# Sample-query broadcast in the even mixer: four partition groups and four PSUM banks instead of one group and two banks

A Trainium2 kernel in raw Bass, reviewed for correctness before it was run.

## The reference

~~~python
import jax, jax.numpy as jnp
from jax import lax
import numpy as np
D_MODEL = 1024
BATCH = 1
SEQ = 512
DEPTH = 2
DEC_BATCH = 8
DEC_SEQ = 1
PAST_LEN = 1024
PAGE_SIZE = 128
HEAD_DIM = 64
N_FOX_HEADS = 8
N_RET_HEADS = 8
FOX_WIDTH = N_FOX_HEADS * HEAD_DIM
RET_WIDTH = N_RET_HEADS * HEAD_DIM
EVEN_IN = 3 * FOX_WIDTH + N_FOX_HEADS + 4 * RET_WIDTH
CONV_WIDTH = 3
D_FF = 2816
Q_BLOCK = 128
RET_CHUNK = 128
RET_ANGLE_BASE = 10000.0
N_EVEN = (DEPTH + 1) // 2
N_ODD = DEPTH // 2
N_MOD = 9
DEEPNORM_ALPHA = (2.0 * DEPTH) ** 0.25
DEEPNORM_BETA = (8.0 * DEPTH) ** -0.25
LN_EPS = 1e-5
GN_EPS = 1e-6
kernel_name = "fox_retnet_shortconv_macaron_deepnorm_adaln_step"
def _layernorm(x, g, b):
    xf = x.astype(jnp.float32)
    mu = jnp.mean(xf, axis=-1, keepdims=True)
    var = jnp.mean(jnp.square(xf - mu), axis=-1, keepdims=True)
    return ((xf - mu) * lax.rsqrt(var + LN_EPS) * g + b).astype(x.dtype)
def _head_norm(o):
    of = o.astype(jnp.float32)
    mu = jnp.mean(of, axis=-1, keepdims=True)
    var = jnp.mean(jnp.square(of - mu), axis=-1, keepdims=True)
    return (of - mu) * lax.rsqrt(var + GN_EPS)
def _swiglu(h, w_in, w_out):
    a, b = jnp.split(h @ w_in, 2, axis=-1)
    return (jax.nn.silu(a) * b) @ w_out
def _rotary(x, pos):
    half = x.shape[-1] // 2
    inv = 1.0 / (RET_ANGLE_BASE ** jnp.linspace(0.0, 1.0, half, dtype=jnp.float32))
    ang = pos.astype(jnp.float32)[:, None] * inv[None, :]
    cos = jnp.cos(ang)[None, :, None, :]
    sin = jnp.sin(ang)[None, :, None, :]
    x1 = x[..., :half].astype(jnp.float32)
    x2 = x[..., half:].astype(jnp.float32)
    return jnp.concatenate([x1 * cos - x2 * sin, x1 * sin + x2 * cos], axis=-1).astype(x.dtype)
def _fox_attend(q, cq, qpos, k, ck, kpos, v):
    s = jnp.einsum('bqhd,bkhd->bhqk', q, k).astype(jnp.float32) * (HEAD_DIM ** -0.5)
    s = s + (jnp.transpose(cq, (0, 2, 1))[:, :, :, None] - jnp.transpose(ck, (0, 2, 1))[:, :, None, :])
    mask = kpos[None, :] <= qpos[:, None]
    s = jnp.where(mask[None, None], s, -jnp.inf)
    p = jax.nn.softmax(s, axis=-1)
    return jnp.einsum('bhqk,bkhd->bqhd', p.astype(v.dtype), v)
def _fox_prompt(q, k, v, logf):
    B, T, H, d = q.shape
    c = jnp.cumsum(logf.astype(jnp.float32), axis=1)
    nb = T // Q_BLOCK
    qb = q.reshape(B, nb, Q_BLOCK, H, d).transpose(1, 0, 2, 3, 4)
    cb = c.reshape(B, nb, Q_BLOCK, H).transpose(1, 0, 2, 3)
    pb = jnp.arange(T, dtype=jnp.int32).reshape(nb, Q_BLOCK)
    kpos = jnp.arange(T, dtype=jnp.int32)
    out = lax.map(lambda a: _fox_attend(a[0], a[1], a[2], k, c, kpos, v), (qb, cb, pb))
    return out.transpose(1, 0, 2, 3, 4).reshape(B, T, H, d)
def _fox_sample(q, k, v, logf, k_past, v_past, logf_past):
    P = k_past.shape[1]
    L = q.shape[1]
    k_all = jnp.concatenate([k_past.astype(k.dtype), k], axis=1)
    v_all = jnp.concatenate([v_past.astype(v.dtype), v], axis=1)
    c_all = jnp.cumsum(jnp.concatenate([logf_past.astype(jnp.float32), logf.astype(jnp.float32)], axis=1), axis=1)
    qpos = P + jnp.arange(L, dtype=jnp.int32)
    kpos = jnp.arange(P + L, dtype=jnp.int32)
    return _fox_attend(q, c_all[:, P:], qpos, k_all, c_all, kpos, v_all)
def _ret_log_decay():
    return jnp.log(1.0 - 2.0 ** (-5.0 - jnp.arange(N_RET_HEADS, dtype=jnp.float32)))
def _ret_chunk(S, q, k, v, lg):
    L = q.shape[1]
    i = jnp.arange(L, dtype=jnp.float32)
    diff = i[:, None] - i[None, :]
    dmask = jnp.where(diff[None] >= 0, jnp.exp(jnp.maximum(diff, 0.0)[None] * lg[:, None, None]), 0.0)
    qf = q.astype(jnp.float32)
    kf = k.astype(jnp.float32)
    vf = v.astype(jnp.float32)
    qk = jnp.einsum('bihd,bjhd->bhij', qf, kf) * dmask[None]
    inner = jnp.einsum('bhij,bjhe->bihe', qk, vf)
    cross = jnp.einsum('bihd,bhde->bihe', qf, S) * jnp.exp((i + 1.0)[:, None] * lg[None, :])[None, :, :, None]
    kd = kf * jnp.exp((L - 1.0 - i)[:, None] * lg[None, :])[None, :, :, None]
    S_new = jnp.exp(L * lg)[None, :, None, None] * S + jnp.einsum('bjhd,bjhe->bhde', kd, vf)
    return S_new, inner + cross
def _ret_scan(q, k, v, S0):
    B, T, H, _ = q.shape
    lg = _ret_log_decay()
    S0 = S0.astype(jnp.float32)
    if T % RET_CHUNK != 0:
        return _ret_chunk(S0, q, k, v, lg)
    n = T // RET_CHUNK
    def to_chunks(a):
        return a.reshape(B, n, RET_CHUNK, H, a.shape[-1]).swapaxes(0, 1)
    S, o = lax.scan(lambda s, a: _ret_chunk(s, a[0], a[1], a[2], lg), S0, (to_chunks(q), to_chunks(k), to_chunks(v)))
    return S, o.swapaxes(0, 1).reshape(B, T, H, -1)
def _even_mixer(h, pos, w_in, b_f, w_out, fox_past, S0):
    B, T, _ = h.shape
    F, R, Hf = FOX_WIDTH, RET_WIDTH, N_FOX_HEADS
    split_at = [F, 2 * F, 3 * F, 3 * F + Hf, 3 * F + Hf + R, 3 * F + Hf + 2 * R, 3 * F + Hf + 3 * R]
    qf, kf, vf, fg, qr, kr, vr, gr = jnp.split(h @ w_in, split_at, axis=-1)
    def heads(a):
        return a.reshape(B, T, -1, HEAD_DIM)
    qf, kf, vf = heads(qf), heads(kf), heads(vf)
    logf = jax.nn.log_sigmoid((fg + b_f).astype(jnp.float32))
    if fox_past is None:
        of = _fox_prompt(qf, kf, vf, logf)
    else:
        of = _fox_sample(qf, kf, vf, logf, fox_past[0], fox_past[1], fox_past[2])
    qr = _rotary(heads(qr), pos)
    kr = _rotary(heads(kr), pos) * (HEAD_DIM ** -0.5)
    S, orr = _ret_scan(qr, kr, heads(vr), S0)
    yr = jax.nn.silu(gr) * _head_norm(orr).reshape(B, T, R).astype(h.dtype)
    y = jnp.concatenate([of.reshape(B, T, F).astype(h.dtype), yr], axis=-1) @ w_out
    return y, kf, vf, logf, S
def _odd_mixer(h, w_in, conv_w, w_out, buf):
    T = h.shape[1]
    b_gate, c_gate, u = jnp.split(h @ w_in, 3, axis=-1)
    u = c_gate * u
    up = jnp.concatenate([buf.astype(u.dtype), u], axis=1)
    z = conv_w[0] * up[:, 0:T]
    for j in range(1, CONV_WIDTH):
        z = z + conv_w[j] * up[:, j:j + T]
    y = (b_gate * z) @ w_out
    return y, up[:, -(CONV_WIDTH - 1):]
def _trunk(x, c, pos, fox_cache, ret_state, conv_state, page_table, w_ada, b_ada, w_ffn_in, w_ffn_out,
           ln_g, ln_b, w_in_even, b_forget, w_out_even, w_in_odd, conv_w, w_out_odd):
    B = x.shape[0]
    ks, vs, lfs, Ss, convs = [], [], [], [], []
    for l in range(DEPTH):
        mods = (jax.nn.silu(c) @ w_ada[l] + b_ada[l]).reshape(B, 1, N_MOD, D_MODEL)
        sh, sc, g = mods[:, :, 0], mods[:, :, 1], mods[:, :, 2]
        f = _swiglu(x * (1.0 + sc) + sh, w_ffn_in[l, 0], w_ffn_out[l, 0])
        x = _layernorm(DEEPNORM_ALPHA * x + 0.5 * g * f, ln_g[l, 0], ln_b[l, 0])
        sh, sc, g = mods[:, :, 3], mods[:, :, 4], mods[:, :, 5]
        h = x * (1.0 + sc) + sh
        if l % 2 == 0:
            e = l // 2
            if fox_cache is None:
                fox_past = None
                s0 = jnp.zeros((B, N_RET_HEADS, HEAD_DIM, HEAD_DIM), jnp.float32)
            else:
                k_pool, v_pool, lf_pool = fox_cache
                fox_past = (k_pool[e][page_table].reshape(B, -1, N_FOX_HEADS, HEAD_DIM),
                            v_pool[e][page_table].reshape(B, -1, N_FOX_HEADS, HEAD_DIM),
                            lf_pool[e][page_table].reshape(B, -1, N_FOX_HEADS))
                s0 = ret_state[e]
            y, kn, vn, lfn, Sn = _even_mixer(h, pos, w_in_even[e], b_forget[e], w_out_even[e], fox_past, s0)
            ks.append(kn)
            vs.append(vn)
            lfs.append(lfn)
            Ss.append(Sn)
        else:
            o = l // 2
            buf = jnp.zeros((B, CONV_WIDTH - 1, D_MODEL), x.dtype) if conv_state is None else conv_state[o]
            y, nbuf = _odd_mixer(h, w_in_odd[o], conv_w[o], w_out_odd[o], buf)
            convs.append(nbuf)
        x = _layernorm(DEEPNORM_ALPHA * x + g * y, ln_g[l, 1], ln_b[l, 1])
        sh, sc, g = mods[:, :, 6], mods[:, :, 7], mods[:, :, 8]
        f = _swiglu(x * (1.0 + sc) + sh, w_ffn_in[l, 1], w_ffn_out[l, 1])
        x = _layernorm(DEEPNORM_ALPHA * x + 0.5 * g * f, ln_g[l, 2], ln_b[l, 2])
    return x, jnp.stack(ks), jnp.stack(vs), jnp.stack(lfs), jnp.stack(Ss), jnp.stack(convs)
def setup_inputs(seed: int = 0) -> dict:
    key = jax.random.key(seed)
    k = jax.random.split(key, 24)
    def nrm(kk, shape, scale):
        return jax.random.normal(kk, shape, jnp.float32) * scale
    n_pages = PAST_LEN // PAGE_SIZE
    used = DEC_BATCH * n_pages
    n_phys = used + max(1, used // 4)
    page_table = jax.random.permutation(k[0], n_phys)[:used].reshape(DEC_BATCH, n_pages).astype(jnp.int32)
    d = D_MODEL
    return {
        "x_prompt": nrm(k[1], (BATCH, SEQ, d), 1.0),
        "x_sample": nrm(k[2], (DEC_BATCH, DEC_SEQ, d), 1.0),
        "cache_k": nrm(k[3], (N_EVEN, n_phys, PAGE_SIZE, N_FOX_HEADS, HEAD_DIM), 1.0),
        "cache_v": nrm(k[4], (N_EVEN, n_phys, PAGE_SIZE, N_FOX_HEADS, HEAD_DIM), 1.0),
        "cache_logf": jax.nn.log_sigmoid(3.0 + nrm(k[5], (N_EVEN, n_phys, PAGE_SIZE, N_FOX_HEADS), 1.0)),
        "state_ret": nrm(k[6], (N_EVEN, DEC_BATCH, N_RET_HEADS, HEAD_DIM, HEAD_DIM), 0.5),
        "state_conv": nrm(k[7], (N_ODD, DEC_BATCH, CONV_WIDTH - 1, d), 1.0),
        "page_table": page_table,
        "c_prompt": nrm(k[8], (BATCH, d), 1.0),
        "c_sample": nrm(k[9], (DEC_BATCH, d), 1.0),
        "w_ada": nrm(k[10], (DEPTH, d, N_MOD * d), 0.5 * d ** -0.5),
        "b_ada": nrm(k[11], (DEPTH, N_MOD * d), 0.01),
        "w_ffn_in": nrm(k[12], (DEPTH, 2, d, 2 * D_FF), d ** -0.5),
        "w_ffn_out": nrm(k[13], (DEPTH, 2, D_FF, d), DEEPNORM_BETA * D_FF ** -0.5),
        "ln_g": 1.0 + nrm(k[14], (DEPTH, 3, d), 0.01),
        "ln_b": nrm(k[15], (DEPTH, 3, d), 0.01),
        "w_in_even": nrm(k[16], (N_EVEN, d, EVEN_IN), d ** -0.5),
        "b_forget": 3.0 + nrm(k[17], (N_EVEN, N_FOX_HEADS), 0.5),
        "w_out_even": nrm(k[18], (N_EVEN, d, d), DEEPNORM_BETA * d ** -0.5),
        "w_in_odd": nrm(k[19], (N_ODD, d, 3 * d), d ** -0.5),
        "conv_w": nrm(k[20], (N_ODD, CONV_WIDTH, d), CONV_WIDTH ** -0.5),
        "w_out_odd": nrm(k[21], (N_ODD, d, d), DEEPNORM_BETA * d ** -0.5),
    }
def reference(x_prompt, x_sample, cache_k, cache_v, cache_logf, state_ret, state_conv, page_table,
              c_prompt, c_sample, w_ada, b_ada, w_ffn_in, w_ffn_out, ln_g, ln_b,
              w_in_even, b_forget, w_out_even, w_in_odd, conv_w, w_out_odd):
    pos_prompt = jnp.arange(x_prompt.shape[1], dtype=jnp.int32)
    pos_sample = PAST_LEN + jnp.arange(x_sample.shape[1], dtype=jnp.int32)
    y_prompt, k_p, v_p, lf_p, ret_p, conv_p = _trunk(
        x_prompt, c_prompt, pos_prompt, None, None, None, None,
        w_ada, b_ada, w_ffn_in, w_ffn_out, ln_g, ln_b,
        w_in_even, b_forget, w_out_even, w_in_odd, conv_w, w_out_odd)
    y_sample, k_s, v_s, lf_s, ret_s, conv_s = _trunk(
        x_sample, c_sample, pos_sample, (cache_k, cache_v, cache_logf), state_ret, state_conv, page_table,
        w_ada, b_ada, w_ffn_in, w_ffn_out, ln_g, ln_b,
        w_in_even, b_forget, w_out_even, w_in_odd, conv_w, w_out_odd)
    return (y_prompt, y_sample, k_p, v_p, lf_p, ret_p, conv_p, k_s, v_s, lf_s, ret_s, conv_s)
_drawn_inputs = setup_inputs
def setup_inputs(seed=0):
    import zlib
    import numpy as np
    out = dict(_drawn_inputs(seed))
    spreads = {}
    factors = {'cache_k': 3.452, 'cache_logf': 23.76}
    for name, (base, spread) in spreads.items():
        noise = np.random.default_rng([zlib.crc32(name.encode()), seed]).standard_normal(out[name].shape)
        drawn = base * np.exp(spread * noise) if base else spread * noise
        out[name] = __import__('jax').numpy.asarray(drawn.astype(out[name].dtype))
    for name, factor in factors.items():
        out[name] = (out[name] * factor).astype(out[name].dtype)
    return out
~~~

## The kernel before

This version passed the check below.

Parts that the change does not touch are left out, as marked.

~~~python
import concourse.bass as bass
from concourse import mybir
from contextlib import ExitStack
import numpy as np
D = 1024
KT = D // 128
SEQ = 512
NS = 8
HP, HS = SEQ // 2, NS // 2
HT = HP + HS
NTOK = SEQ + NS
DFF = 2816
FT = DFF // 128
FH = FT // 2
NSUB = 6
MT = 3 * KT
ALPHA = 4.0 ** 0.25
LN_EPS = 1e-5
GN_EPS = 1e-6
NH = 8
HD = 64
FOXW = NH * HD
PAGE = 128
NPG = 8
QSCALE = HD ** -0.5
SQUARES_WITH = {4: (0, 1), 5: (2, 3), 6: (4, 5, 6), 7: (7,)}
LAG = 4
CENTRE = 1
MODULATE_AT = 6
NADA = 3
ADA_W = 256
GROUPS = MT * 128 // ADA_W
GATE_GROUP = 2 * D // ADA_W
PIECES = {2: ((0, 1), (2,), (3, 4), (5,)), 1: ((0, 1, 2), (3, 4, 5))}
FFN = (0, 2, 3, 5)
EVEN, ODD = 1, 4
CH_IN = {0: 2 * FT, 1: 28, 2: 2 * FT, 3: 2 * FT, 4: 24, 5: 2 * FT}
CH_OUT = {0: 2 * KT, 1: KT, 2: 2 * KT, 3: 2 * KT, 4: KT, 5: 2 * KT}
def chunks_before(n, second=False):
    return sum(CH_IN[i] + CH_OUT[i] for i in range(n)) + (CH_IN[n] if second else 0)
def mod_steps_before(n):
    return 4 + 7 * (n - 1) if n else 0
def ffns_before(n):
    return sum(1 for i in FFN if i < n)
def host_tables():
    p = np.arange(128)
    f = np.float32
    ident = np.eye(128, dtype=f)
    ones = np.ones((128, 128), f)
    sel = np.zeros((128, 8, 128), f)
    for r in range(8):
        sel[r, r, :] = 1
    delta = np.zeros((128, 8, 8), f)
    for r in range(8):
        delta[r::32, r, :] = 1
    lg = np.log(f(1.0) - f(2.0) ** (f(-5.0) - np.arange(NH, dtype=f))).astype(f)
    gdec = np.zeros((128, 4), f)
    for m in range(4):
        gdec[:64, m] = np.exp(lg[2 * m])
        gdec[64:, m] = np.exp(lg[2 * m + 1])
    tail = np.zeros((128, 4, 8), f)
    for j in range(4):
        for h in range(8):
            tail[:, j, h] = np.exp((f(SEQ - 1.0) - (128 * j + p).astype(f)) * lg[h])
    heads = np.zeros((128, 544), f)
    for m in range(4):
        heads[:64, m * 8 + 2 * m] = heads[64:, m * 8 + 2 * m + 1] = 1.0 / HD
        heads[2 * m, 32 + m * 128:32 + m * 128 + 64] = heads[2 * m + 1, 32 + m * 128 + 64:32 + m * 128 + 128] = 1
    bd = np.zeros((128, 128), f)
    bd[:64, :64] = bd[64:, 64:] = 1.0 / HD
    unit = np.zeros((128, 8, 8), f)
    unit[:, np.arange(8), np.arange(8)] = 1
    two_parts = np.zeros((128, 9), f)
    two_parts[np.arange(18), np.arange(18) % 9] = 1
    res = np.concatenate([ident, ones, ones / D, p[:, None].astype(f), gdec, tail.reshape(128, 32),
                          delta.reshape(128, 64), sel.reshape(128, 1024), bd, unit.reshape(128, 64), two_parts], axis=1)
    tri = np.zeros((128, 896), f)
    tri[np.arange(896)[None, :] - 384 >= p[:, None]] = 1
# ... lines 79 to 86 left out
    cos = np.tile(np.cos(ang), (4, 1)).astype(f)
# ... lines 88 to 91 left out
    for h in range(NH):
        decay[h] = np.where(diff >= 0, np.exp(np.maximum(diff, 0).astype(f) * lg[h]), f(0))
    return res.astype(f), even.astype(f), decay, heads
def build_step(nc, a, out, last=NSUB):
    F32 = mybir.dt.float32
    F32R = mybir.dt.float32r
    I32 = mybir.dt.int32
    ALU = mybir.AluOpType
    ACT = mybir.ActivationFunctionType
    AX = mybir.AxisListType.X
    n_phys = a["cache_k"].shape[1]
    ctx = ExitStack()
    with ctx:
# ... lines 105 to 117 left out
        def sem(name):
            return ctx.enter_context(nc.semaphore(name))
        x = new("x", [128, KT, 2, HT])
        R_H = region(2 * 4 * KT * NTOK)
        h_hi = put("h_hi", [128, KT, 2, HT], F32R, R_H)
        h_lo = put("h_lo", [128, KT, 2, HT], F32R, R_H + 4 * KT * NTOK)
        R_HID = region(2 * 4 * FT * NTOK)
        hid_hi = put("hid_hi", [128, FT, 2, HT], F32R, R_HID)
        hid_lo = put("hid_lo", [128, FT, 2, HT], F32R, R_HID + 4 * FT * NTOK)
        raw = new("raw", [128, 2, FH, 128])
        w_hi = new("w_hi", [128, 2, FH, 128], F32R)
        w_lo = new("w_lo", [128, 2, FH, 128], F32R)
        R_ADA = region(4 * 4096)
        ada_w = put("ada_w", [128, NADA, KT // 2, ADA_W], F32, R_ADA)
        ada_sums = put("ada_sums", [18, ADA_W], F32, R_ADA + NADA * 4096)
        ada_parts = {place: tuple(put(f"ada_{part}_{name}", [128, NADA, KT // 2, ADA_W], F32R, at + u * NADA * 4096)
                                  for u, part in enumerate(("hi", "lo")))
                     for place, name, at in ((False, "h", R_H), (True, "proj", R_HID))}
        R_TMP = region(5 * 4 * NTOK)
        ada_rows = put("ada_rows", [9, 4, 512], F32, R_TMP)
        x_rows = put("x_rows", [128, 4, D], F32, R_H)
        p_rows = put("p_rows", [128, 4, 128], F32, R_H + 16384)
        s_rows = put("s_rows", [NS, D], F32, R_H + 16384 + 2048)
        ada_first = put("ada_first", [128, 4, KT, 512], F32, R_HID + 4 * KT * NTOK)
        ada_fifth = put("ada_fifth", [128, KT, 512], F32, R_ADA)
        h32 = put("h32", [128, KT, 2, HT], F32, R_HID)
        y_rows = put("y_rows", [128, 4, D], F32, R_HID)
        ys_rows = put("ys_rows", [NS, D], F32, R_HID + 16384)
        silu_a = put("silu_a", [128, 2, 2, HT], F32, R_TMP)
        gated = put("gated", [128, 2, 2, HT], F32, R_TMP + 8 * NTOK)
        tile_sum = put("tile_sum", [128, 2, HT], F32, R_TMP)
        mean = put("mean", [128, 2, HT], F32, R_TMP)
        shift = put("shift", [128, 2, HT], F32, R_TMP + 4 * NTOK)
        sq_sum = put("sq_sum", [128, 2, HT], F32, R_TMP + 8 * NTOK)
        rdev = put("rdev", [128, 2, HT], F32, R_TMP + 8 * NTOK)
        sq = put("sq", [128, 2, 2, HT], F32, R_TMP + 12 * NTOK)
        dev = sq[:, 0]
        res = new("res", [128, 1710])
        ident, ones, mean_w = res[:, 0:128], res[:, 128:256], res[:, 256:384]
        lane, gdec = res[:, 384:385], res[:, 385:389]
        tail = res[:, 389:421].rearrange("p (j h) -> p j h", j=4)
        delta = res[0:8, 421:485].rearrange("p (b h) -> p b h", b=8)
        sel = res[0:8, 485:1509].rearrange("p (r c) -> p r c", r=8)
        head_mean = res[:, 1509:1637]
        two_parts = res[0:18, 1701:1710]
        unit = res[:, 1637:1701].rearrange("p (b c) -> p b c", b=8)
        own_head = res[:, 421:485].rearrange("p (h c) -> p h c", h=8)[:, :, 0:1]
        params = new("params", [128, 4 * 128])
        c_t = new("c_t", [128, KT, 9])
        c_act = new("c_act", [128, KT, 9])
        c_parts = new("c_parts", [128, KT, 18], F32R)
        mod = new("mod", [128, 2, MT, 9])
        mod_b = new("mod_b", [128, KT, 9])
        samp8 = new("samp8", [128, 8])
        samp_t = new("samp_t", [128, KT, 8])
        eps_ln = new("eps_ln", [128, 1])
        LN_G, LN_B, CONV_W, C_AT = 144, 192, 256, 280
        QF, KF, VF, QR, KR, VR, GR = range(0, 28, 4)
        proj = put("proj", [128, 28, NTOK], F32, R_HID)
        R_TOK = R_HID + 28 * 4 * NTOK
        kf_tok, vf_tok, vr_tok, kr_tok = (put(t, [128, 4, FOXW], F32, R_TOK + 8192 * u)
                                          for u, t in enumerate(("kf_tok", "vf_tok", "vr_tok", "kr_tok")))
        q_all = put("q_all", [128, NS, FOXW], F32, R_TOK)
        logf_pool = put("logf_pool", [n_phys, PAGE, NH], F32, R_TOK + 16384)
        page_ids = put("page_ids", [n_phys, NS * NPG], I32, R_TOK + 20480)
        page_f = put("page_f", [n_phys, NS * NPG], F32, R_TOK + 20736)
        one_hot = put("one_hot", [n_phys, NS * NPG], F32, R_TOK + 20992)
        q_s = put("q_s", [NS, FOXW], F32, R_TOK + 24576)
        s_prod = put("s_prod", [NS, FOXW], F32, R_TMP + 8192)
        R_PT = R_H + 4 * 2320
        even_t = put("even_t", [128, 2320], F32, R_H)
        tri, strict, causal, perm = even_t[:, 0:896], even_t[:, 896:1024], even_t[:, 1024:1152], even_t[:, 1152:1280]
        cos_t, sin_t = even_t[:, 1280:1800], even_t[:, 1800:2320]
        own_parts = [put(t, [128, n, FOXW], F32, at) for t, n, at in
                     (("own_a", 4, R_TOK + 24576), ("own_b", 2, R_H), ("own_c", 2, R_H + 4 * 1280))]
        own = [part[:, i, :] for part, n in zip(own_parts, (4, 2, 2)) for i in range(n)]
        k_s, v_s, vr_s = (put(t, [NS, FOXW], F32, R_PT + 2048 * u) for u, t in enumerate(("k_s", "v_s", "vr_s")))
        later = put("later", [128, NS * NH, NPG], F32, R_PT + 6144)
        p_t = put("p_t", [128, 4, SEQ], F32, R_PT)
        kv_s = put("kv_s", [128, NS, 4, HD], F32, R_PT + 8192)
        probs = put("probs", [128, 2, 1280], F32, R_PT + 8192)
        ret_a1 = put("ret_a1", [128, 1280], F32, R_PT + 8192 + 10240)
        state = put("state", [128, NS, 4, HD], F32, R_TMP)
        ret_a0 = put("ret_a0", [128, 1280], F32, R_TMP)
        ret_a = (ret_a0, ret_a1)
        rot = put("rot", [128, 2, NTOK], F32, R_PT + 8192)
        hn_sq = put("hn_sq", [128, 2, NTOK], F32, R_TMP)
        hn_dev = put("hn_dev", [NH, NTOK], F32, R_TMP + 8 * NTOK)
        heads_t = put("heads_t", [128, 544], F32, R_TOK)
        to_row = heads_t[:, 0:32].rearrange("p (m h) -> p m h", m=4)
        from_row = heads_t[0:8, 32:544].rearrange("p (m c) -> p m c", m=4)
        pages = put("pages", [128, 2, 4, FOXW], F32, R_ADA)
        decay = new("decay", [128, 2, SEQ])
        c_heads = new("c_heads", [NH, SEQ])
# ... lines 212 to 216 left out
        fg_lo = new("fg_lo", [128, KT, NH], F32R)
        fg_rows = put("fg_rows", [NH, NTOK], F32, R_TMP + 8192)
        b_fg = new("b_fg", [128, NH])
        logf, lf_a, lf_b = (put(t, [128, 5, NH], F32, R_TOK + 32768 + 160 * u) for u, t in enumerate(("logf", "lf_a", "lf_b")))
        c_cols, n_max, row_sum = (put(t, shape, F32, R_PT + 8192 + 10240 + 5120 + 128 * u) for u, (t, shape) in enumerate(
            (("c_cols", [128, 4, NH]), ("n_max", [128, NH * 4]), ("row_sum", [128, NH * 4]))))
# ... lines 223 to 225 left out
        PJ = (0, 128, 384, 768)
        AK = (0, 512, 896, 1152)
        mix_hi = put("mix_hi", [128, KT, 2, HT], F32R, R_HID)
        mix_lo = put("mix_lo", [128, KT, 2, HT], F32R, R_HID + 4 * KT * NTOK)
        R_ODD = R_HID + 8 * KT * NTOK
        cg = put("cg", [128, 2, HT], F32, R_ODD)
# ... lines 232 to 239 left out
        ps = ctx.enter_context(nc.psum_tensor("ps", [128, 8, 512], F32))
# ... lines 241 to 367 left out
        def _(sp):
# ... lines 369 to 381 left out
            def even_loads(chunk):
                c0 = chunks_before(EVEN)
                for k in range(2):
                    chunk(c0 + k, k, even_in[:, :, k * 128:(k + 1) * 128], KT)
                sp.dma_start(w_fg[:, :, :], even_in[:, :, 3 * FOXW:3 * FOXW + NH]).then_inc(ev("fg_in"), 16)
                sp.dma_start(b_fg[:, :], a["b_forget"][0].partition_broadcast(128)).then_inc(ev("fg_in"), 16)
                def columns(i, m0):
# ... lines 389 to 452 left out
                for t in range(2):
                    store(sp, rp[t], ret_state[64 * t:64 * t + 64])
            sp.dma_start(res[:, :], a["t_res"]).then_inc(consts_in, 16)
            b_rows = a["b_ada"].rearrange("l (r c) -> (l r) c", c=128)
            parts = [(0, 0, b_rows[0:128]), (1, 0, b_rows[128:144]),
# ... lines 458 to 532 left out
        def _(pool):
            def even_pool():
                pool.wait_ge(chunk_used, chunks_before(EVEN) + 28)
                pool.wait_ge(ev("lf_past_ready"), 1)
                past = lf_past[:, :, :, :].rearrange("p b h g -> p (b h) g")
                pool.memset(later[:, :, NPG - 1:NPG], 0.0).then_inc(ev("later_ready"), 1)
# ... lines 539 to 543 left out
                for u in range(8):
                    pool.wait_ge(ev("rot_made"), u + 1)
                    pool.tensor_tensor(proj[:, QR + u], proj[:, QR + u], cos_t, ALU.mult).then_inc(ev("rot_cos"), 1)
            pool.memset(eps_ln[:, :], LN_EPS / ALPHA ** 2).then_inc(eps_ready, 1)
            pool.memset(eps_gn[:, :], GN_EPS).then_inc(eps_ready, 1)
# ... lines 549 to 585 left out
        def _(pe):
# ... lines 587 to 646 left out
            def first_turned(g):
                pe.wait_ge(rows_copied, g + 1)
                for q in range(4 * g, 4 * g + 4):
                    pe.transpose(ps[:, 6 if g < 4 else 7, q * 9:q * 9 + 9],
                                 ada_rows[:, g % 4, (q % 4) * 128:(q % 4) * 128 + 128], ident[0:9, 0:9]).then_inc(ada_used, 1)
            pe.wait_ge(cond_ready, 1)
            first_rows(0, range(KT))
# ... lines 654 to 657 left out
            for t in range(KT):
                if t >= 2:
                    pe.wait_ge(x_copied, t - 1)
                for j in range(4):
                    mm = pe.transpose(ps[:, 2 + t % 2, j * 128:(j + 1) * 128], x_rows[:, j, t * 128:(t + 1) * 128], ident)
                mm.then_inc(x_t, 1)
            for t in range(KT):
                mm = pe.transpose(ps[:, 4, t * 8:t * 8 + 8], s_rows[:, t * 128:(t + 1) * 128], ident[0:8, 0:8])
            mm.then_inc(x_t, 1)
            first_rows(2, range(KT))
# ... lines 668 to 685 left out
                pe.wait_ge(squared, KT * (n + 1))
                for half in range(2):
                    mm = pe.matmul(ps[:, half, 0:HT], mean_w, sq[:, (KT - 1) % 2, half, :], start=False, stop=True)
                mm.then_inc(var_done, 1)
            def even_pe():
                c0 = chunks_before(EVEN)
                def body(i):
                    for k in range(2):
                        pe.wait_ge(ev("copied"), 2 * (i * 2 + k - 1))
                        product(c0 + i * 2 + k, k, k, KT, h_hi, h_lo)
                first_products(EVEN, 0, 1)
                pe.wait_ge(mod_steps, mod_steps_before(EVEN + 1))
                body(1)
                pe.wait_ge(ev("pool_in"), 32)
                pe.wait_ge(ev("one_hot_ready"), 1)
                by_head = ps[:, 5, :].rearrange("p (b h g) -> p b h g", b=NS, h=NH)
                for h in range(NH):
                    mm = pe.matmul(by_head[:, :, h, :], logf_pool[:, :, h], one_hot[:, :], start=True, stop=True)
                mm.then_inc(ev("gates_pe"), 1)
                pe.wait_ge(ev("copied"), 8)
                for m in range(4):
                    mm = pe.transpose(ps[0:NS, 4, m * 128:(m + 1) * 128], proj[:, QF + m, SEQ:NTOK], ident)
                mm.then_inc(ev("gates_pe"), 1)
                pe.wait_ge(ev("fg_cut"), 2)
                for t in range(KT):
                    for step, (w, v) in enumerate(((fg_hi, h_hi), (fg_hi, h_lo), (fg_lo, h_hi))):
                        for half in range(2):
                            mm = pe.matmul(ps[0:NH, 6 + half, 0:HT], w[:, t, :], v[:, t, half, :],
                                           start=t == 0 and step == 0, stop=t == KT - 1 and step == 2)
                mm.then_inc(ev("gates_pe"), 1)
                pe.wait_ge(ev("fg_copied"), 2)
                for j in range(5):
                    n = 128 if j < 4 else NS
                    mm = pe.transpose(ps[0:n, 7, j * NH:(j + 1) * NH], fg_rows[:, j * 128:j * 128 + n], ident[0:NH, 0:NH])
                mm.then_inc(ev("gates_pe"), 1)
                pe.wait_ge(ev("q_s_ready"), 1)
                for b in range(NS):
                    if b >= 2:
                        pe.wait_ge(ev("q_spread_copied"), b - 1)
                    pe.matmul(ps[:, 4 + 2 * (b % 2), :], sel[:, b, :], q_s[:, :], start=True, stop=True
                              ).then_inc(ev("q_spread"), 1)
                with pe.Fori(2, 14) as i:
                    body(i)
                pe.wait_ge(ev("copied"), 2 * 28)
                def by_token(tile, count0):
                    for j in range(4):
                        count = count0 + j
                        if count >= 4:
                            pe.wait_ge(ev("tok_copied"), count - 3)
                        for m in range(4):
                            mm = pe.transpose(ps[:, count % 4, m * 128:(m + 1) * 128],
                                              proj[:, tile + m, j * 128:(j + 1) * 128], ident)
                        mm.then_inc(ev("tok_t"), 1)
                for count0, tile in ((0, KF), (4, VF), (8, VR)):
                    by_token(tile, count0)
                pe.wait_ge(ev("tables_in"), 16)
                for u in range(8):
                    if u >= 2:
                        pe.wait_ge(ev("rot_read"), u - 1)
                    for half in range(2):
                        mm = pe.matmul(ps[:, 4 + 2 * (u % 2) + half, 0:HT], perm, proj[:, QR + u, half * HT:(half + 1) * HT],
                                       start=True, stop=True)
                    mm.then_inc(ev("rot_made"), 1)
# ... lines 749 to 758 left out
                for u, first in enumerate((KF, VF, VR)):
                    for m in range(4):
                        mm = pe.transpose(ps[0:NS, 4 + u, m * 128:(m + 1) * 128], proj[:, first + m, SEQ:NTOK], ident)
                    mm.then_inc(ev("s_rows_t"), 1)
                pe.wait_ge(ev("k_scaled"), 1)
                by_token(KR, 12)
                pe.wait_ge(ev("kr_copied"), 4)
                pe.wait_ge(ev("fg_z"), 2)
                for m in range(4):
                    for j in range(4):
# ... lines 769 to 782 left out
                for b in range(NS):
                    for t in range(2):
                        mm = pe.matmul(ps[64 * t:64 * t + 64, b // 2, (b % 2) * 256:(b % 2) * 256 + 256], sel[:, b, 0:64],
                                       vr_s[:, :].rearrange("b (m t e) -> b t m e", m=4, t=2)[:, t], start=True, stop=True)
                    if b % 2:
                        mm.then_inc(ev("vr_spread"), 1)
                pe.wait_ge(ev("s_reduced"), 2)
                pe.transpose(ps[0:64, 4, 0:128], sm["max"][:, :], ident).then_inc(ev("s_turned"), 1)
                pe.wait_ge(ev("s_reduced"), 3)
                pe.matmul(ps[:, 5, 64:128], ones[0:64, :], sm["den"][0:64, :], start=True, stop=True).then_inc(ev("s_turned"), 1)
# ... lines 793 to 802 left out
                def score(h, j):
                    r, m = slice(64 * (h % 2), 64 * (h % 2) + 64), h // 2
                    if j == 0:
                        if h:
                            pe.wait_ge(ev("bias_done"), 4 * h)
                        pe.matmul(ps[:, 6, :], sel[:, h, :], c_heads[:, :], start=True, stop=True).then_inc(ev("c_spread"), 1)
                    u = 8 * h + j
                    if u >= 2:
                        pe.wait_ge(ev("score_read"), u - 1)
                    if j < 4:
                        pe.matmul(ps[:, u % 2, 0:(j + 1) * 128], proj[r, QF + m, j * 128:(j + 1) * 128],
                                  proj[r, KF + m, 0:(j + 1) * 128], start=True, stop=True).then_inc(ev("scores_done"), 1)
                    else:
                        k = j - 4
                        pe.matmul(ps[:, u % 2, 0:SEQ - k * 128], proj[r, KR + m, k * 128:(k + 1) * 128],
                                  proj[r, QR + m, k * 128:SEQ], start=True, stop=True).then_inc(ev("scores_done"), 1)
                def page_values(b, g):
                    k = g // 4
# ... lines 821 to 900 left out
            def odd_pe():
# ... lines 902 to 919 left out
                pe.transpose(ps[:, 7, 0:128], tail_s[:, :, :, :].rearrange("p b j t -> p (b j t)"), ident)
                pe.transpose(ps[0:2 * KT, 7, 128:256], tail_p[:, :, :].rearrange("p j t -> p (j t)"), ident).then_inc(ev("tails_t"), 1)
                pe.wait_ge(ev("mixed_lo"), KT)
            def second_product(n, body):
# ... lines 924 to 998 left out
        def _(act):
# ... lines 1000 to 1034 left out
            def even_act():
                c0 = chunks_before(EVEN)
                def body(i, more=True):
                    for k in range(2):
                        m = i * 2 + k
                        if more:
                            cut(c0 + m + 2, k, KT)
                        else:
                            act.wait_ge(chunk_used, c0 + m + 1)
                        tile = proj[:, bass.ds(m, 1)].rearrange("p a c -> p (a c)")
                        act.activation(tile[:, 0:SEQ].rearrange("p (h c) -> p h c", h=2), ps[:, 2 * k:2 * k + 2, 0:HP],
                                       ACT.Identity).then_inc(ev("copied"), 1)
                        act.activation(tile[:, SEQ:NTOK].rearrange("p (h c) -> p h c", h=2), ps[:, 2 * k:2 * k + 2, HP:HT],
                                       ACT.Identity).then_inc(ev("copied"), 1)
                body(0)
                affine(EVEN - 1)
                act.wait_ge(ev("fg_in"), 32)
                act.activation(fg_hi[:, :, :], w_fg[:, :, :], ACT.Identity).then_inc(ev("fg_cut"), 1)
                body(1)
                act.wait_ge(ev("gates_pe"), 1)
                act.activation(lf_past[:, :, :, :].rearrange("p b h g -> p (b h g)"), ps[:, 5, :], ACT.Identity
                               ).then_inc(ev("lf_past_ready"), 1)
                act.wait_ge(ev("gates_pe"), 2)
                act.activation(q_s[:, :], ps[0:NS, 4, :], ACT.Identity).then_inc(ev("q_s_ready"), 1)
                act.wait_ge(ev("gates_pe"), 3)
                act.activation(fg_rows[:, 0:SEQ].rearrange("p (h c) -> p h c", h=2), ps[0:NH, 6:8, 0:HP], ACT.Identity
                               ).then_inc(ev("fg_copied"), 1)
                act.activation(fg_rows[:, SEQ:NTOK].rearrange("p (h c) -> p h c", h=2), ps[0:NH, 6:8, HP:HT], ACT.Identity
                               ).then_inc(ev("fg_copied"), 1)
                for b in range(NS):
                    act.wait_ge(ev("q_spread"), b + 1)
                    act.activation(q_all[:, b, :], ps[:, 4 + 2 * (b % 2), :], ACT.Identity).then_inc(ev("q_spread_copied"), 1)
                both = lambda v: (v[:, 0:4, :], v[0:NS, 4, :])
                act.wait_ge(ev("fg_z"), 2)
                for k, (d, v) in enumerate(zip(both(lf_b), both(lf_a))):
                    act.activation(d, v, ACT.Abs).then_inc(ev("fg_abs"), 1)
                act.wait_ge(ev("fg_abs"), 2)
                for v in both(lf_b):
                    act.activation(v, v, ACT.Exp, scale=-1.0).then_inc(ev("fg_exp"), 1)
                act.wait_ge(ev("fg_exp"), 2)
                for v in both(lf_b):
                    act.activation(v, v, ACT.Ln, bias=1.0).then_inc(ev("fg_ln"), 1)
                with act.Fori(2, 13) as i:
                    body(i)
                body(13, more=False)
                act.wait_ge(ev("k_read"), 2 * NS)
                for count in range(12):
                    act.wait_ge(ev("tok_t"), count + 1)
                    act.activation((kf_tok, vf_tok, vr_tok)[count // 4][:, count % 4, :], ps[:, count % 4, :], ACT.Identity
                                   ).then_inc(ev("tok_copied"), 1)
                for m in range(4):
                    act.activation(proj[:, GR + m], proj[:, GR + m], ACT.Silu).then_inc(ev("gate_silu"), 1)
                act.wait_ge(ev("c_made"), 1)
                act.activation(c_cols[:, :, :].rearrange("p j h -> p (j h)"), ps[:, 5, 0:4 * NH], ACT.Identity).then_inc(ev("c_copied"), 1)
                act.activation(c_heads[:, :], ps[0:NH, 6, :], ACT.Identity).then_inc(ev("c_copied"), 1)
                for u, rows in enumerate((k_s, v_s, vr_s)):
                    act.wait_ge(ev("s_rows_t"), u + 1)
                    act.activation(rows[:, :], ps[0:NS, 4 + u, :], ACT.Identity).then_inc(ev("tok_copied"), 1)
# ... lines 1093 to 1102 left out
                for t in range(2):
                    r = slice(64 * t, 64 * t + 64)
                    act.activation(proj[r, VR:VR + 4, SEQ:NTOK], ps[r, t, 256:288].rearrange("p (m b) -> p m b", m=4),
                                   ACT.Identity).then_inc(ev("ret_s_copied"), 1)
                def bias(h):
# ... lines 1108 to 1138 left out
                for m in range(4):
                    act.wait_ge(ev("hn_centred"), m + 1)
                    if m >= 2:
                        act.wait_ge(ev("hn_var"), m - 1)
                    act.activation(hn_sq[:, m % 2, :], proj[:, VR + m], ACT.Square).then_inc(ev("hn_sq_done"), 1)
                act.wait_ge(ev("hn_var"), 4)
                act.activation(hn_dev[:, :].rearrange("p (h c) -> p h c", h=2), ps[0:NH, 0:2, 0:HT], ACT.Sqrt,
# ... lines 1146 to 1296 left out
        def _(dve):
# ... lines 1298 to 1424 left out
            def rest():
                dve.wait_ge(ev("chained"), chained[0])
            def chain(instruction):
                link(instruction)
                rest()
            def even_dve():
                dve.wait_ge(ev("fg_cut"), 1)
                dve.tensor_tensor(fg_lo[:, :, :], w_fg[:, :, :], fg_hi[:, :, :].bitcast(F32), ALU.subtract).then_inc(ev("fg_cut"), 1)
                dve.wait_ge(ev("pool_in"), 32)
                chain(dve.tensor_copy(page_f[:, :], page_ids[:, :]))
                dve.tensor_scalar(one_hot[:, :], page_f[:, :], lane[0:n_phys, :], None, ALU.is_equal).then_inc(ev("one_hot_ready"), 1)
                both = lambda v: (v[:, 0:4, :], v[0:NS, 4, :])
                dve.wait_ge(ev("gates_pe"), 4)
                dve.wait_ge(ev("fg_in"), 32)
                dve.tensor_tensor(lf_a[:, 0:4, :], ps[:, 7, 0:4 * NH].rearrange("p (j h) -> p j h", j=4),
                                  b_fg[:, :].unsqueeze(1).to_broadcast([128, 4, NH]), ALU.add).then_inc(ev("fg_z"), 1)
                dve.tensor_tensor(lf_a[0:NS, 4, :], ps[0:NS, 7, 4 * NH:5 * NH], b_fg[0:NS, :], ALU.add).then_inc(ev("fg_z"), 1)
                dve.wait_ge(ev("fg_abs"), 2)
                dve.wait_ge(ev("fg_z"), 2)
                for v in both(lf_a):
                    link(dve.tensor_scalar(v, v, 0.0, None, ALU.min))
# ... lines 1446 to 1450 left out
                dve.tensor_tensor(sm["col"][0:NS, :].rearrange("p (b h) -> p b h", b=NS),
                                  logf[0:NS, 4:5, :].to_broadcast([NS, NS, NH]), delta, ALU.mult).then_inc(ev("lfnd_ready"), 1)
                dve.wait_ge(ev("q_spread_copied"), NS)
                with dve.Fori(0, NS) as b:
                    for k in range(2):
                        dve.wait_ge(page_full[k], b * 64 + 64)
                        q_b = q_all[:, bass.ds(b, 1)].to_broadcast([128, 4, FOXW])
                        dve.tensor_tensor(pages[:, k], pages[:, k], q_b, ALU.mult).then_inc(ev("k_prod"), 1)
                        dve.wait_ge(ev("k_prod"), b * 2 + k + 1)
                        dve.tensor_reduce(s_samp[:, bass.ds(b, 1), :, 4 * k:4 * k + 4].rearrange("p a h g -> p (a g) h"),
                                          pages[:, k].rearrange("p g (h d) -> p g h d", h=NH), AX, ALU.add
                                          ).then_inc(ev("k_read"), 1)
                for u in range(8):
                    tile = proj[:, QR + u]
                    dve.wait_ge(ev("rot_made"), u + 1)
                    dve.tensor_tensor(rot[:, u % 2, :].rearrange("p (h c) -> p h c", h=2), pair(2 + u % 2),
                                      sin_t.rearrange("p (h c) -> p h c", h=2), ALU.mult).then_inc(ev("rot_read"), 1)
                    rest()
                    dve.wait_ge(ev("rot_read"), u + 1)
                    dve.wait_ge(ev("rot_cos"), u + 1)
                    link(dve.tensor_tensor(tile, tile, rot[:, u % 2, :], ALU.add))
                rest()
                for m in range(4):
                    link(dve.tensor_scalar(proj[:, KR + m], proj[:, KR + m], QSCALE, None, ALU.mult))
                rest()
                dve.wait_ge(ev("state_in"), 32)
                dve.tensor_tensor(state[:, :, :, :], state[:, :, :, :],
                                  gdec.unsqueeze(1).unsqueeze(3).to_broadcast([128, NS, 4, HD]), ALU.mult
                                  ).then_inc(ev("k_scaled"), 1)
                dve.wait_ge(ev("tok_copied"), 15)
                chain(dve.tensor_tensor(s_prod[:, :], q_s[:, :], k_s[:, :], ALU.mult))
                chain(dve.tensor_reduce(sm["den"][0:NS, 0:NH], s_prod[:, :].rearrange("p (h d) -> p h d", h=NH), AX, ALU.add))
                chain(dve.tensor_scalar(sm["den"][0:NS, 0:NH], sm["den"][0:NS, 0:NH], QSCALE, None, ALU.mult))
                dve.tensor_tensor(sm["max"][0:NS, :].rearrange("p (b h) -> p b h", b=NS),
                                  sm["den"][0:NS, 0:NH].unsqueeze(1).to_broadcast([NS, NS, NH]), delta, ALU.mult
                                  ).then_inc(ev("s_reduced"), 1)
                for j in range(4):
                    dve.wait_ge(ev("tok_t"), 13 + j)
                    dve.tensor_tensor(kr_tok[:, j, :].rearrange("p (h d) -> p h d", h=NH),
                                      ps[:, j, :].rearrange("p (h d) -> p h d", h=NH),
                                      tail[:, j, :].unsqueeze(2).to_broadcast([128, NH, HD]), ALU.mult).then_inc(ev("kr_copied"), 1)
                s_all = s_samp[:, :, :, :].rearrange("p b h g -> p (b h g)")
                s_pg = s_samp[:, :, :, :].rearrange("p b h g -> p (b h) g")
                wide = lambda v: v.unsqueeze(2).to_broadcast([128, 64, NPG])
                dve.wait_ge(ev("s_turned"), 1)
                link(dve.tensor_copy(sm["new"][:, :], ps[:, 5, 0:64]))
                dve.wait_ge(ev("after_made"), 1)
                chain(dve.scalar_tensor_tensor(s_all, s_all, QSCALE, ps[:, 6, :], ALU.mult, ALU.add))
                chain(dve.tensor_reduce(sm["max"][:, :], s_pg, AX, ALU.max))
                rest()
                dve.tensor_tensor(sm["max"][:, :], sm["max"][:, :], sm["new"][:, :], ALU.max).then_inc(ev("s_reduced"), 1)
                k_b = proj[:, KR:KR + 4, SEQ:NTOK].rearrange("p m b -> p b m")
                for g in range(4):
                    dve.wait_ge(ev("vr_spread"), g + 1)
# ... lines 1505 to 1510 left out
                dve.wait_ge(ev("s_turned"), 2)
                chain(dve.tensor_reduce(sm["col"][0:64, 0:1], ps[0:64, 4, 0:128], AX, ALU.max))
                dve.tensor_scalar(sm["den"][0:64, :], ident[0:64, 0:64], sm["col"][0:64, 0:1], None, ALU.mult
                                  ).then_inc(ev("s_reduced"), 1)
                dve.wait_ge(ev("s_turned"), 3)
# ... lines 1516 to 1519 left out
                dve.wait_ge(ev("s_turned"), 4)
                chain(dve.tensor_tensor(sm["den"][:, :], sm["new"][:, :], ps[:, 5, 128:192], ALU.add))
                chain(dve.reciprocal(sm["den"][:, :], sm["den"][:, :]))
                link(dve.tensor_tensor(sm["new"][:, :], sm["new"][:, :], sm["den"][:, :], ALU.mult))
                link(dve.tensor_tensor(s_pg, s_pg, wide(sm["den"][:, :]), ALU.mult))
# ... lines 1525 to 1527 left out
                dve.wait_ge(ev("p_samp"), 1)
                chain(dve.tensor_reduce(sm["den"][0:NS, 0:NH], sm["col"][0:NS, :].rearrange("p (b h) -> p h b", b=NS), AX, ALU.add))
                dve.tensor_tensor(s_prod[:, :].rearrange("p (h d) -> p h d", h=NH), v_s[:, :].rearrange("p (h d) -> p h d", h=NH),
                                  sm["den"][0:NS, 0:NH].unsqueeze(2).to_broadcast([NS, NH, HD]), ALU.mult).then_inc(ev("new_v"), 1)
                def masked_scores(h):
# ... lines 1533 to 1560 left out
                for h in range(NH):
# ... lines 1562 to 1569 left out
                    if h % 2:
                        m = h // 2
                        dve.wait_ge(ev("ret_av"), h + 1)
                        dve.tensor_copy(proj[:, VR + m, 0:SEQ], ps[:, 5, :]).then_inc(ev("o_read"), 1)
                        dve.wait_ge(ev("fox_av"), h + 1)
                        dve.tensor_copy(proj[:, VF + m, 0:SEQ], ps[:, 4, :]).then_inc(ev("o_read"), 1)
                for m in range(4):
                    tile = proj[:, VR + m]
# ... lines 1578 to 1583 left out
                dve.wait_ge(ev("new_v"), 1)
                dve.tensor_tensor(s_prod[:, :], s_prod[:, :], ps[0:NS, 2, :], ALU.add).then_inc(ev("fox_rows"), 1)
                def low_part(t):
                    dve.wait_ge(ev("cat_hi"), t + 1)
# ... lines 1588 to 1687 left out
INPUTS = ["x_prompt", "x_sample", "cache_k", "cache_v", "cache_logf", "state_ret", "state_conv", "page_table",
          "c_prompt", "c_sample", "w_ada", "b_ada", "w_ffn_in", "w_ffn_out", "ln_g", "ln_b", "w_in_even",
          "b_forget", "w_out_even", "w_in_odd", "conv_w", "w_out_odd"]
OUTPUTS = [("y_prompt", (1, SEQ, D)), ("y_sample", (NS, 1, D)),
# ... lines 1692 to 1695 left out
def kernel(**inputs):
# ... lines 1697 to 1701 left out
    a = {name: nc.dram_tensor(name, v.shape, mybir.dt.from_np(v.dtype), kind="ExternalInput").ap()
         for name, v in arrays.items()}
    out = {name: nc.dram_tensor("out_" + name, shape, mybir.dt.float32, kind="ExternalOutput").ap()
# ... lines 1705 to 1709 left out
~~~

## The change

The eight sample queries must be broadcast to all 128 partitions, one row at a time, before the cached-key scores are formed. The change places four copies of the query rows at partitions 0, 32, 64 and 96, so that four consecutive broadcast matmuls use different row groups of the PE array. Their results go to banks 4 to 7, so four can be outstanding before ScalarE must free one. `sel` gains the matching ones in every quadrant, and one ScalarE copy moves all the query groups to SBUF.

~~~diff
--- before.py
+++ after.py
@@ -48,9 +48,9 @@
     ident = np.eye(128, dtype=f)
     ones = np.ones((128, 128), f)
     sel = np.zeros((128, 8, 128), f)
     for r in range(8):
-        sel[r, r, :] = 1
+        sel[r::32, r, :] = 1
     delta = np.zeros((128, 8, 8), f)
     for r in range(8):
         delta[r::32, r, :] = 1
     lg = np.log(f(1.0) - f(2.0) ** (f(-5.0) - np.arange(NH, dtype=f))).astype(f)
@@ -157,8 +157,9 @@
         lane, gdec = res[:, 384:385], res[:, 385:389]
         tail = res[:, 389:421].rearrange("p (j h) -> p j h", j=4)
         delta = res[0:8, 421:485].rearrange("p (b h) -> p b h", b=8)
         sel = res[0:8, 485:1509].rearrange("p (r c) -> p r c", r=8)
+        sel_wide = res[:, 485:1509].rearrange("p (r c) -> p r c", r=8)
         head_mean = res[:, 1509:1637]
         two_parts = res[0:18, 1701:1710]
         unit = res[:, 1637:1701].rearrange("p (b c) -> p b c", b=8)
         own_head = res[:, 421:485].rearrange("p (h c) -> p h c", h=8)[:, :, 0:1]
@@ -181,9 +182,9 @@
         logf_pool = put("logf_pool", [n_phys, PAGE, NH], F32, R_TOK + 16384)
         page_ids = put("page_ids", [n_phys, NS * NPG], I32, R_TOK + 20480)
         page_f = put("page_f", [n_phys, NS * NPG], F32, R_TOK + 20736)
         one_hot = put("one_hot", [n_phys, NS * NPG], F32, R_TOK + 20992)
-        q_s = put("q_s", [NS, FOXW], F32, R_TOK + 24576)
+        q_s = put("q_s", [128, FOXW], F32, R_TOK + 24576)
         s_prod = put("s_prod", [NS, FOXW], F32, R_TMP + 8192)
         R_PT = R_H + 4 * 2320
         even_t = put("even_t", [128, 2320], F32, R_H)
         tri, strict, causal, perm = even_t[:, 0:896], even_t[:, 896:1024], even_t[:, 1024:1152], even_t[:, 1152:1280]
@@ -703,9 +704,11 @@
                     mm = pe.matmul(by_head[:, :, h, :], logf_pool[:, :, h], one_hot[:, :], start=True, stop=True)
                 mm.then_inc(ev("gates_pe"), 1)
                 pe.wait_ge(ev("copied"), 8)
                 for m in range(4):
-                    mm = pe.transpose(ps[0:NS, 4, m * 128:(m + 1) * 128], proj[:, QF + m, SEQ:NTOK], ident)
+                    for j in range(4):
+                        mm = pe.matmul(ps[32 * j:32 * j + NS, 4, m * 128:(m + 1) * 128], proj[:, QF + m, SEQ:NTOK], ident,
+                                       start=True, stop=True)
                 mm.then_inc(ev("gates_pe"), 1)
                 pe.wait_ge(ev("fg_cut"), 2)
                 for t in range(KT):
                     for step, (w, v) in enumerate(((fg_hi, h_hi), (fg_hi, h_lo), (fg_lo, h_hi))):
@@ -718,12 +721,15 @@
                     n = 128 if j < 4 else NS
                     mm = pe.transpose(ps[0:n, 7, j * NH:(j + 1) * NH], fg_rows[:, j * 128:j * 128 + n], ident[0:NH, 0:NH])
                 mm.then_inc(ev("gates_pe"), 1)
                 pe.wait_ge(ev("q_s_ready"), 1)
+                pe.wait_ge(ev("lf_past_ready"), 1)
+                pe.wait_ge(ev("fg_z"), 2)
                 for b in range(NS):
-                    if b >= 2:
-                        pe.wait_ge(ev("q_spread_copied"), b - 1)
-                    pe.matmul(ps[:, 4 + 2 * (b % 2), :], sel[:, b, :], q_s[:, :], start=True, stop=True
+                    r, j = 32 * (b % 4), b % 4
+                    if b >= 4:
+                        pe.wait_ge(ev("q_spread_copied"), b - 3)
+                    pe.matmul(ps[:, 4 + j, :], sel_wide[r:r + NS, b, :], q_s[r:r + NS, :], start=True, stop=True
                               ).then_inc(ev("q_spread"), 1)
                 with pe.Fori(2, 14) as i:
                     body(i)
                 pe.wait_ge(ev("copied"), 2 * 28)
@@ -1054,17 +1060,17 @@
                 act.wait_ge(ev("gates_pe"), 1)
                 act.activation(lf_past[:, :, :, :].rearrange("p b h g -> p (b h g)"), ps[:, 5, :], ACT.Identity
                                ).then_inc(ev("lf_past_ready"), 1)
                 act.wait_ge(ev("gates_pe"), 2)
-                act.activation(q_s[:, :], ps[0:NS, 4, :], ACT.Identity).then_inc(ev("q_s_ready"), 1)
+                act.activation(q_s[:, :], ps[:, 4, :], ACT.Identity).then_inc(ev("q_s_ready"), 1)
                 act.wait_ge(ev("gates_pe"), 3)
                 act.activation(fg_rows[:, 0:SEQ].rearrange("p (h c) -> p h c", h=2), ps[0:NH, 6:8, 0:HP], ACT.Identity
                                ).then_inc(ev("fg_copied"), 1)
                 act.activation(fg_rows[:, SEQ:NTOK].rearrange("p (h c) -> p h c", h=2), ps[0:NH, 6:8, HP:HT], ACT.Identity
                                ).then_inc(ev("fg_copied"), 1)
                 for b in range(NS):
                     act.wait_ge(ev("q_spread"), b + 1)
-                    act.activation(q_all[:, b, :], ps[:, 4 + 2 * (b % 2), :], ACT.Identity).then_inc(ev("q_spread_copied"), 1)
+                    act.activation(q_all[:, b, :], ps[:, 4 + b % 4, :], ACT.Identity).then_inc(ev("q_spread_copied"), 1)
                 both = lambda v: (v[:, 0:4, :], v[0:NS, 4, :])
                 act.wait_ge(ev("fg_z"), 2)
                 for k, (d, v) in enumerate(zip(both(lf_b), both(lf_a))):
                     act.activation(d, v, ACT.Abs).then_inc(ev("fg_abs"), 1)
@@ -1477,9 +1483,9 @@
                 dve.tensor_tensor(state[:, :, :, :], state[:, :, :, :],
                                   gdec.unsqueeze(1).unsqueeze(3).to_broadcast([128, NS, 4, HD]), ALU.mult
                                   ).then_inc(ev("k_scaled"), 1)
                 dve.wait_ge(ev("tok_copied"), 15)
-                chain(dve.tensor_tensor(s_prod[:, :], q_s[:, :], k_s[:, :], ALU.mult))
+                chain(dve.tensor_tensor(s_prod[:, :], q_s[0:NS, :], k_s[:, :], ALU.mult))
                 chain(dve.tensor_reduce(sm["den"][0:NS, 0:NH], s_prod[:, :].rearrange("p (h d) -> p h d", h=NH), AX, ALU.add))
                 chain(dve.tensor_scalar(sm["den"][0:NS, 0:NH], sm["den"][0:NS, 0:NH], QSCALE, None, ALU.mult))
                 dve.tensor_tensor(sm["max"][0:NS, :].rearrange("p (b h) -> p b h", b=NS),
                                   sm["den"][0:NS, 0:NH].unsqueeze(1).to_broadcast([NS, NS, NH]), delta, ALU.mult
~~~

## The check

The check is the build for the chip, then a run in the instruction-level simulator with its race detector on. The run must end, and the outputs must be finite and agree with the reference within bounds. The ways it can end:

A. it passes
B. a data race: two accesses to the same memory (SBUF, PSUM or DRAM) that nothing orders, a PSUM bank conflict among them
C. a semaphore race: a wait that different increments can meet, or an increment or clear that is not ordered with a wait and can change what the wait sees
D. deadlock or hang: instructions wait on each other for ever, whether the build finds the cycle, the simulator stops, or the run times out
E. NaN or inf turns up in an output or on the way
F. wrong values: finite, but they differ from the reference by more than the check allows
G. a read of memory that was never written or still holds another tile's data, or an access out of bounds
H. the build refuses the kernel: no space, an operand or instruction that the hardware rules do not allow, or a check of the builder such as low-precision accumulation
I. the chip stops the program with an error

## The review, before the run

**Initialisation of bank 4 (least trusted).** The new matmuls write `ps[32 * j:32 * j + NS, 4, m * 128:(m + 1) * 128]`. That covers partitions 0–7, 32–39, 64–71 and 96–103, which is 32 of 128. The copy then became `act.activation(q_s[:, :], ps[:, 4, :], ...)`, which reads 128 partitions × 512 columns. The old copy read `ps[0:NS, 4, :]`, exactly what had been written.

The other 96 partitions therefore need an earlier writer over all 512 columns.
- The `s_rows` transposes reach only columns 0–63 of bank 4.
- Products and statistics are `0:HT` wide, so they stop at column 260.
- The x transposes use banks 2 and 3, `by_head` uses bank 5, and `first_turned` uses banks 6 and 7.
- Conditioning rows occupy 9 or 18 partitions.
- The parameter transposes are hidden. The `params` layout seems to end at 280 + 72 = 352, so three 128-column tiles would hold it. Even if they landed in bank 4, columns 384–511 would stay untouched.

No visible line fills partitions 8–31 of bank 4 at columns 260–511 before this point, and the diff adds no memset. `start=True` does not help: the Trainium skill's "PSUM — Partial Sum Buffer" says it clears status bits, not data, and only named partitions receive output. The simulator holds NaN there, so this ACT instruction reads never-written PSUM.

The spare lanes are not consumed. The spread matmuls take `q_s[r:r + NS, :]`, and DVE takes `q_s[0:NS, :]`. Final outputs would be right, so failure depends on the simulator objecting at the read or at the NaN it produces. `own_head` suggests a similar quadrant layout later, after `q_spread` and other steps have filled whole banks; this use comes earlier.

**Banks 4–7 as spread targets: safe.** Bank 4 is freed by `q_s_ready`, and bank 5 by the new `lf_past_ready` wait. Bank 6 is freed by `fg_copied` ≥ 2. Bank 7 is last read by the two DVE adds, covered by the new `fg_z` ≥ 2 wait.

**Counts: safe.** For b ≥ 4, PE waits `q_spread_copied` ≥ b − 3, meaning the copy of b − 4 has finished, and that copy used the same bank. ACT waits `q_spread` ≥ b + 1 and reads `4 + b % 4`, which matches. The rotations that reuse banks 4–7 follow `copied` ≥ 56, whose last increments come after all eight spread copies in ACT order.

**Deadlock: none.** DVE issues `fg_z` before it waits for `fg_abs`. It needs only `gates_pe` 4 and loads, none of which depend on the spread. ACT issues `lf_past_ready` after `gates_pe` 1.

**SBUF overlay: safe.** `q_s` still takes 2048 bytes per partition at `R_TOK + 24576`, but now on every partition. It overlies old `hid_lo`, whose PE reads precede `gates_pe` 2. It also overlies `kr_tok[:, 0]`, which DVE writes after `tok_t` 13 and after its own `s_prod` read. `ada_first` ends 640 bytes below it, and `one_hot` also ends below it.

**Values: correct on live rows.** `sel[r::32, r, :]` leaves rows 0–7 unchanged for the other `sel` users. In each group only row b is one for index b, so the product is query b on every partition. A matmul of `proj[:, QF + m, SEQ:NTOK]` against `ident` gives the same [8, 128] block as the transpose. Repeated `start=True` across column blocks is harmless without accumulation.

**Hardware rules: probably safe.** Row and column positions 0/32/64/96 are legal by the skill's "TensorE: Matmul & The Clock Gate". Different row groups target different banks, and the four column tiles sharing bank 4 use disjoint quadrants. A builder limit on base partition 96 is a small residual risk.

Chances: A 20%, B 4%, C 1%, D 1%, E 22%, F 3%, G 42%, H 6%, I 1%.

Forecast: G

## The result

The version read memory that it had not written, or went out of bounds.

~~~text
RuntimeError: Attempt to read data for psum tensor ps (id: 1) accessed memory that's partially uninitialized
~~~

## The repair

A later version passed the same check. Against the failing version:

~~~diff
--- before.py
+++ after.py
@@ -698,18 +698,20 @@
                 pe.wait_ge(mod_steps, mod_steps_before(EVEN + 1))
                 body(1)
                 pe.wait_ge(ev("pool_in"), 32)
                 pe.wait_ge(ev("one_hot_ready"), 1)
                 by_head = ps[:, 5, :].rearrange("p (b h g) -> p b h g", b=NS, h=NH)
                 for h in range(NH):
                     mm = pe.matmul(by_head[:, :, h, :], logf_pool[:, :, h], one_hot[:, :], start=True, stop=True)
                 mm.then_inc(ev("gates_pe"), 1)
                 pe.wait_ge(ev("copied"), 8)
+                for half in range(2):
+                    pe.matmul(ps[:, 4, half * 256:half * 256 + 256], ident, res[:, 0:256], start=True, stop=True)
                 for m in range(4):
                     for j in range(4):
                         mm = pe.matmul(ps[32 * j:32 * j + NS, 4, m * 128:(m + 1) * 128], proj[:, QF + m, SEQ:NTOK], ident,
                                        start=True, stop=True)
                 mm.then_inc(ev("gates_pe"), 1)
                 pe.wait_ge(ev("fg_cut"), 2)
                 for t in range(KT):
                     for step, (w, v) in enumerate(((fg_hi, h_hi), (fg_hi, h_lo), (fg_lo, h_hi))):
                         for half in range(2):
~~~

## Why

**The fault.** Two changed lines disagree about how much of PSUM bank 4 holds data. TensorE now writes four copies of the query rows with this line:

`mm = pe.matmul(ps[32 * j:32 * j + NS, 4, m * 128:(m + 1) * 128], proj[:, QF + m, SEQ:NTOK], ident,`

`NS` is 8 and `j` runs 0 to 3. The rows written are therefore partitions 0–7, 32–39, 64–71 and 96–103, 32 partitions in all. Over the four values of `m` the columns cover 0–511.

ScalarE then evacuates the bank with this line:

`act.activation(q_s[:, :], ps[:, 4, :], ACT.Identity).then_inc(ev("q_s_ready"), 1)`

It reads 128 × 512 = 65536 elements. The matmuls just before it supply 32 × 512 = 16384 of them. The other 49152, on 96 partitions, must come from some earlier writer of bank 4. The version before the change read only `ps[0:NS, 4, :]`, exactly what its transposes had written.

**Order of events.**
1. TensorE issues the sixteen narrow matmuls, and the last one raises `gates_pe` to 2.
2. ScalarE passes `act.wait_ge(ev("gates_pe"), 2)` and copies the whole bank.
3. Some of the bytes it reads have never been written, and the simulator stops with "accessed memory that's partially uninitialized" on tensor `ps`.

The semaphore order is right; waiting longer would not help. `start=True` does not help either, because it does not initialise the partitions that a matmul does not name.

**The repair.** Two matmuls come first on TensorE:

`pe.matmul(ps[:, 4, half * 256:half * 256 + 256], ident, res[:, 0:256], start=True, stop=True)`

Each writes all 128 partitions and 256 columns, so the two cover the whole bank. The data is `res[:, 0:256]`, the identity and the ones matrix, so the filler is finite. The narrow matmuls follow on the same engine and overwrite their own rows with `start=True`. The new matmuls carry no `then_inc`, so every `gates_pe` count stays the same. The existing wait for 2 covers them, since matmuls complete in program order.

This cures the undefined read rather than moving it: every byte that the copy takes now has a writer. No useful value changes, because no line shown consumes the filler rows of `q_s`. The spread takes `q_s[r:r + NS, :]` and DVE takes `q_s[0:NS, :]`.

All lines of the repair serve this purpose; nothing unrelated is mixed in. Four copies limited to `32 * j:32 * j + NS` on both sides would also avoid the read (not run).

**What is not settled.** The message names the tensor `ps`, not the bank or the instruction. The attribution rests on the repair: filling bank 4 alone is what made the check pass. The later full-bank reads, `ps[:, 4 + b % 4, :]`, follow matmuls that write all 128 partitions. Which of the 49152 elements were really unwritten cannot be counted, because parts of the earlier TensorE code are left out.

## On a chip

Probably no harm on a chip (not run): the copy would move whatever earlier instructions or an earlier kernel left in those partitions, since the Trainium skill's "PSUM — Partial Sum Buffer" says that data persists there and reads as 0.0 in the first kernel of a fresh process. By the code, the stale rows of `q_s` feed neither the spread matmuls nor the DVE product, so the outputs would not depend on them.

## The review in hindsight

The review was right, in both cause and letter. The deciding step was to set the written partitions, "32 of 128", against the read of "128 partitions × 512 columns", and then to look for an earlier writer of bank 4 wide enough to cover the rest.

It also separated two questions correctly. No line shown consumes the spare lanes, so wrong values were unlikely, yet the read itself could still be refused.

One supporting step was weak. It said the `params` layout "seems to end at 280 + 72 = 352, so three 128-column tiles would hold it", and concluded that columns 384–511 would stay untouched. The named offsets do support 352, but the code declares `params = new("params", [128, 4 * 128])`, and `p_rows` has four 128-column slots too. Four transposes could have covered all 512 columns of a bank. The lines that would say which bank they use are left out, so this suspicion was not really closed. The result shows that part of what the copy reads was unwritten, but not whether that step was right.

## What to carry to other kernels

When a change replaces one dense block by copies at partitions 0, 32, 64 and 96, count the partitions written and compare them with the partitions that the evacuating instruction reads. One instruction spanning all the groups also reads the gaps between them, and those need a writer even if no later instruction uses the result. `start=True` fills no gap: the Trainium skill's "PSUM — Partial Sum Buffer" says it clears status bits, not data. Either fill the whole region first, as the passing version does, and check that the fill is ordered before both the copies and the read, or narrow the read (not run).
